# Router and first-expert lead-in: bias matmuls moved earlier, bank and semaphore reassignment around the first row gather

A Trainium2 kernel in raw Bass, reviewed for correctness before it was run.

## The reference

~~~python
import jax
import jax.numpy as jnp
from jax import lax
import numpy as np
D_MODEL = 1024
BATCH = 1
SEQ = 256
DEPTH = 1
RET_HEADS = 4
RET_DK = 64
RET_DV = 128
RET_CHUNK = 128
RET_THETA = 10000.0
MOBA_HEADS = 8
MOBA_DH = 64
MOBA_BLOCK = 256
MOBA_TOPK = 3
MOBA_Q_CHUNK = 16
ROPE_THETA = 500000.0
ROPE_DIM = MOBA_DH // 4
RET_QK_W = RET_HEADS * RET_DK
RET_V_W = RET_HEADS * RET_DV
MOBA_W = MOBA_HEADS * MOBA_DH
D_MIX = RET_V_W + MOBA_W
D_IN = 2 * RET_QK_W + 2 * RET_V_W + 3 * MOBA_W
SPLITS = [int(v) for v in np.cumsum([RET_QK_W, RET_QK_W, RET_V_W, RET_V_W, MOBA_W, MOBA_W])]
N_EXPERTS = 32
TOP_K = 4
D_EXPERT = D_MODEL
SWIGLU_LIMIT = 7.0
SWIGLU_ALPHA = 1.702
MOE_BLOCK = 256
RMS_EPS = 1e-5
GN_EPS = 1e-6
NEG_INF = -1e30
kernel_name = "hybrid_retention_moba_moe_layer"
def rms_norm(x, w):
    xf = x.astype(jnp.float32)
    y = xf * lax.rsqrt(jnp.mean(xf * xf, axis=-1, keepdims=True) + RMS_EPS)
    return (y * w.astype(jnp.float32)).astype(x.dtype)
def rotary(x, pos, rot_dim, theta):
    half = rot_dim // 2
    inv_freq = theta ** (-2.0 * jnp.arange(half, dtype=jnp.float32) / rot_dim)
    ang = pos.astype(jnp.float32)[:, None] * inv_freq[None, :]
    cos = jnp.cos(ang)[None, :, None, :]
    sin = jnp.sin(ang)[None, :, None, :]
    xf = x.astype(jnp.float32)
    x1 = xf[..., :half]
    x2 = xf[..., half:rot_dim]
    out = jnp.concatenate([x1 * cos - x2 * sin, x1 * sin + x2 * cos, xf[..., rot_dim:]], axis=-1)
    return out.astype(x.dtype)
def retention(q, k, v):
    b, s, h, dk = q.shape
    dv = v.shape[-1]
    c = RET_CHUNK
    nc = s // c
    to_chunks = lambda t: t.reshape(b, nc, c, h, t.shape[-1]).transpose(0, 3, 1, 2, 4).astype(jnp.float32)
    qc = to_chunks(q)
    kc = to_chunks(k) * (dk ** -0.5)
    vc = to_chunks(v)
    log_g = jnp.log1p(-jnp.exp2(-5.0 - jnp.arange(h, dtype=jnp.float32)))
    idx = jnp.arange(c, dtype=jnp.float32)
    rel = idx[:, None] - idx[None, :]
    decay = jnp.where(rel >= 0, jnp.exp(log_g[:, None, None] * jnp.maximum(rel, 0.0)), 0.0)
    scores = jnp.einsum("bhcnd,bhcmd->bhcnm", qc, kc) * decay[:, None]
    inner = jnp.einsum("bhcnm,bhcme->bhcne", scores, vc)
    zeta = jnp.exp(log_g[:, None] * (c - 1.0 - idx))
    chunk_state = jnp.einsum("bhcmd,bhcme->bhcde", kc * zeta[:, None, :, None], vc)
    chunk_decay = jnp.exp(log_g * c)[:, None, None]
    def step(r, u):
        return chunk_decay * r + u, r
    _, r_prev = lax.scan(step, jnp.zeros((b, h, dk, dv), jnp.float32), chunk_state.transpose(2, 0, 1, 3, 4))
    r_prev = r_prev.transpose(1, 2, 0, 3, 4)
    xi = jnp.exp(log_g[:, None] * (idx + 1.0))
    cross = jnp.einsum("bhcnd,bhcde->bhcne", qc * xi[:, None, :, None], r_prev)
    return (inner + cross).transpose(0, 2, 3, 1, 4).reshape(b, s, h, dv)
def moba_attention(q, k, v):
    b, h, s, d = q.shape
    nb = -(-s // MOBA_BLOCK)
    sp = nb * MOBA_BLOCK
    pad = [(0, 0), (0, 0), (0, sp - s), (0, 0)]
    q = jnp.pad(q, pad)
    k = jnp.pad(k, pad)
    v = jnp.pad(v, pad)
    kb = k.reshape(b, h, nb, MOBA_BLOCK, d)
    vb = v.reshape(b, h, nb, MOBA_BLOCK, d)
    k_mean = jnp.mean(kb.astype(jnp.float32), axis=3)
    gate = jnp.einsum("bhsd,bhnd->bhsn", q.astype(jnp.float32), k_mean)
    q_blk = jnp.arange(sp) // MOBA_BLOCK
    fully_past = jnp.arange(nb)[None, :] < q_blk[:, None]
    gate = jnp.where(fully_past, gate, NEG_INF)
    k_sel = max(1, min(MOBA_TOPK, nb - 1))
    _, sel = lax.top_k(gate, k_sel)
    nq = sp // MOBA_Q_CHUNK
    qs = q.reshape(b, h, nq, MOBA_Q_CHUNK, d).transpose(2, 0, 1, 3, 4)
    sels = sel.reshape(b, h, nq, MOBA_Q_CHUNK, k_sel).transpose(2, 0, 1, 3, 4)
    gather = jax.vmap(jax.vmap(lambda blocks, ids: blocks[ids]))
    scale = d ** -0.5
    key_in_blk = jnp.arange(MOBA_BLOCK)
    slot_ids = jnp.arange(k_sel)
    def query_chunk(args):
        ci, q_c, sel_c = args
        q0 = ci * MOBA_Q_CHUNK
        blk = q0 // MOBA_BLOCK
        k_own = lax.dynamic_index_in_dim(kb, blk, axis=2, keepdims=False)
        v_own = lax.dynamic_index_in_dim(vb, blk, axis=2, keepdims=False)
        k_g = gather(kb, sel_c)
        v_g = gather(vb, sel_c)
        s_own = jnp.einsum("bhqd,bhld->bhql", q_c, k_own, preferred_element_type=jnp.float32) * scale
        q_in_blk = q0 % MOBA_BLOCK + jnp.arange(MOBA_Q_CHUNK)
        s_own = jnp.where(key_in_blk[None, :] <= q_in_blk[:, None], s_own, NEG_INF)
        s_sel = jnp.einsum("bhqd,bhqkld->bhqkl", q_c, k_g, preferred_element_type=jnp.float32) * scale
        s_sel = jnp.where((slot_ids < blk)[:, None], s_sel, NEG_INF)
        n_sel = k_sel * MOBA_BLOCK
        logits = jnp.concatenate([s_sel.reshape(b, h, MOBA_Q_CHUNK, n_sel), s_own], axis=-1)
        p = jax.nn.softmax(logits, axis=-1)
        p_sel = p[..., :n_sel].reshape(b, h, MOBA_Q_CHUNK, k_sel, MOBA_BLOCK).astype(v.dtype)
        p_own = p[..., n_sel:].astype(v.dtype)
        return (jnp.einsum("bhqkl,bhqkld->bhqd", p_sel, v_g, preferred_element_type=jnp.float32)
                + jnp.einsum("bhql,bhld->bhqd", p_own, v_own, preferred_element_type=jnp.float32))
    out = lax.map(query_chunk, (jnp.arange(nq), qs, sels))
    return out.transpose(1, 2, 0, 3, 4).reshape(b, h, sp, d)[:, :, :s]
def clamped_swiglu(u):
    gate, lin = jnp.split(u, 2, axis=-1)
    gate = jnp.minimum(gate, SWIGLU_LIMIT)
    lin = jnp.clip(lin, -SWIGLU_LIMIT, SWIGLU_LIMIT)
    return gate * jax.nn.sigmoid(SWIGLU_ALPHA * gate) * (lin + 1.0)
def moe_ffn(h, w_router, b_router, w1, b1, w2, b2):
    n, d = h.shape
    logits = jnp.dot(h, w_router, preferred_element_type=jnp.float32) + b_router.astype(jnp.float32)
    top_logit, top_e = lax.top_k(logits, TOP_K)
    gate = jax.nn.softmax(top_logit, axis=-1)
    n_pairs = n * TOP_K
    e_flat = top_e.reshape(n_pairs)
    order = jnp.argsort(e_flat).astype(jnp.int32)
    e_sorted = e_flat[order]
    counts = jnp.bincount(e_flat, length=N_EXPERTS).astype(jnp.int32)
    padded = (counts + MOE_BLOCK - 1) // MOE_BLOCK * MOE_BLOCK
    start = jnp.cumsum(counts) - counts
    pad_end = jnp.cumsum(padded)
    pad_start = pad_end - padded
    dest = pad_start[e_sorted] + jnp.arange(n_pairs, dtype=jnp.int32) - start[e_sorted]
    n_blocks = -(-n_pairs // MOE_BLOCK) + N_EXPERTS
    slot_pair = jnp.full((n_blocks * MOE_BLOCK,), n_pairs, dtype=jnp.int32).at[dest].set(order)
    slot_tok = slot_pair // TOP_K
    slot_gate = jnp.concatenate([gate.reshape(n_pairs), jnp.zeros((1,), gate.dtype)])[slot_pair]
    block_expert = jnp.minimum(
        jnp.searchsorted(pad_end, jnp.arange(n_blocks, dtype=jnp.int32) * MOE_BLOCK, side="right"),
        N_EXPERTS - 1)
    h_pad = jnp.concatenate([h, jnp.zeros((1, d), h.dtype)], axis=0)
    def expert_block(acc, xs):
        tok, g, e = xs
        u = jnp.dot(h_pad[tok], w1[e], preferred_element_type=jnp.float32) + b1[e]
        y = jnp.dot(clamped_swiglu(u).astype(h.dtype), w2[e], preferred_element_type=jnp.float32) + b2[e]
        return acc.at[tok].add(y * g[:, None]), None
    acc, _ = lax.scan(expert_block, jnp.zeros((n + 1, d), jnp.float32),
                      (slot_tok.reshape(n_blocks, MOE_BLOCK), slot_gate.reshape(n_blocks, MOE_BLOCK), block_expert))
    return acc[:n].astype(h.dtype)
def setup_inputs(seed: int = 0) -> dict:
    key = jax.random.key(seed)
    ks = jax.random.split(key, 13)
    f32 = jnp.float32
    nrm = lambda k, shape, scale: jax.random.normal(k, shape, f32) * scale
    return {
        "x": nrm(ks[0], (BATCH, SEQ, D_MODEL), 1.0),
        "norm1_w": 1.0 + nrm(ks[1], (DEPTH, D_MODEL), 0.02),
        "w_in": nrm(ks[2], (DEPTH, D_MODEL, D_IN), D_MODEL ** -0.5),
        "ret_norm_w": 1.0 + nrm(ks[3], (DEPTH, RET_V_W), 0.02),
        "w_out": nrm(ks[4], (DEPTH, D_MIX, D_MODEL), D_MIX ** -0.5),
        "norm2_w": 1.0 + nrm(ks[5], (DEPTH, D_MODEL), 0.02),
        "w_router": nrm(ks[6], (DEPTH, D_MODEL, N_EXPERTS), D_MODEL ** -0.5),
        "b_router": nrm(ks[7], (DEPTH, N_EXPERTS), 0.01),
        "w1": nrm(ks[8], (DEPTH, N_EXPERTS, D_MODEL, 2 * D_EXPERT), D_MODEL ** -0.5),
        "b1": nrm(ks[9], (DEPTH, N_EXPERTS, 2 * D_EXPERT), 0.01),
        "w2": nrm(ks[10], (DEPTH, N_EXPERTS, D_EXPERT, D_MODEL), D_EXPERT ** -0.5),
        "b2": nrm(ks[11], (DEPTH, N_EXPERTS, D_MODEL), 0.01),
        "final_norm_w": 1.0 + nrm(ks[12], (D_MODEL,), 0.02),
    }
def reference(x, norm1_w, w_in, ret_norm_w, w_out, norm2_w, w_router, b_router, w1, b1, w2, b2, final_norm_w):
    b, s, d = x.shape
    pos = jnp.arange(s)
    for i in range(DEPTH):
        h = rms_norm(x, norm1_w[i])
        proj = jnp.dot(h, w_in[i])
        rq, rk, rv, rg, mq, mk, mv = jnp.split(proj, SPLITS, axis=-1)
        rq = rotary(rq.reshape(b, s, RET_HEADS, RET_DK), pos, RET_DK, RET_THETA)
        rk = rotary(rk.reshape(b, s, RET_HEADS, RET_DK), pos, RET_DK, RET_THETA)
        ret = retention(rq, rk, rv.reshape(b, s, RET_HEADS, RET_DV))
        mu = jnp.mean(ret, axis=-1, keepdims=True)
        var = jnp.mean(jnp.square(ret - mu), axis=-1, keepdims=True)
        ret = ((ret - mu) * lax.rsqrt(var + GN_EPS)).reshape(b, s, RET_V_W) * ret_norm_w[i].astype(jnp.float32)
        ret = (jax.nn.silu(rg.astype(jnp.float32)) * ret).astype(x.dtype)
        mq = rotary(mq.reshape(b, s, MOBA_HEADS, MOBA_DH), pos, ROPE_DIM, ROPE_THETA).transpose(0, 2, 1, 3)
        mk = rotary(mk.reshape(b, s, MOBA_HEADS, MOBA_DH), pos, ROPE_DIM, ROPE_THETA).transpose(0, 2, 1, 3)
        mv = mv.reshape(b, s, MOBA_HEADS, MOBA_DH).transpose(0, 2, 1, 3)
        moba = moba_attention(mq, mk, mv).transpose(0, 2, 1, 3).reshape(b, s, MOBA_W).astype(x.dtype)
        x = x + jnp.dot(jnp.concatenate([ret, moba], axis=-1), w_out[i])
        h2 = rms_norm(x, norm2_w[i]).reshape(b * s, d)
        x = x + moe_ffn(h2, w_router[i], b_router[i], w1[i], b1[i], w2[i], b2[i]).reshape(b, s, d)
    return rms_norm(x, final_norm_w)
_drawn_inputs = setup_inputs
def setup_inputs(seed=0):
    import zlib
    import numpy as np
    out = dict(_drawn_inputs(seed))
    spreads = {}
    factors = {'b1': 8.0, 'b2': 8.0, 'final_norm_w': 2.884}
    for name, (base, spread) in spreads.items():
        noise = np.random.default_rng([zlib.crc32(name.encode()), seed]).standard_normal(out[name].shape)
        drawn = base * np.exp(spread * noise) if base else spread * noise
        out[name] = jnp.asarray(drawn.astype(out[name].dtype))
    for name, factor in factors.items():
        out[name] = (out[name] * factor).astype(out[name].dtype)
    return out
~~~

## The kernel before

This version passed the check below.

Parts that the change does not touch are left out, as marked.

~~~python
import concourse.bass as bass
from concourse import mybir
from contextlib import ExitStack
F32 = mybir.dt.float32
BF16 = mybir.dt.bfloat16
I32 = mybir.dt.int32
ALU = mybir.AluOpType
ACT = mybir.ActivationFunctionType
AX = mybir.AxisListType
P = 128
SEQ = 256
T = SEQ // P
D = 1024
C = D // P
RET_HEADS, RET_DK, RET_DV = 4, 64, 128
MOBA_HEADS, MOBA_DH, MOBA_ROPE = 8, 64, 16
D_IN = 3072
E = 32
TOPK = 4
F = 1024
SLOTS = 64
ROUNDS = SEQ // SLOTS
BANK = 512
LIMIT, ALPHA = 7.0, 1.702
RMS_EPS, GN_EPS = 1e-5, 1e-6
SLOTS_1M = 24
SLOT_COLS = 2048
PAIRS = SLOTS_1M // 2
WIN_COLS = SLOT_COLS // C
WIN_CHUNKS = D_IN // WIN_COLS
WOUT_CHUNKS = C // 2
HEAD_CHUNKS = WIN_CHUNKS + WOUT_CHUNKS
W1_CHUNKS = C // 2
W2_CHUNKS = C // 4
STEP_CHUNKS = W1_CHUNKS + W2_CHUNKS
ROUND_CHUNKS = E * STEP_CHUNKS
PEEL = 6
UNROLL = 12
ITERS = (E - PEEL - 2) // UNROLL
TURNS = UNROLL * STEP_CHUNKS // PAIRS
LAST = E - 1
BIAS_STEP, RESID_STEP, READ_STEP = 14, 20, 22
LAST_PARTS = [(0, 2), (2, 3), (3, 4)]
END_HALVES = [(LAST, W1_CHUNKS), (LAST, W1_CHUNKS + 1), (E, 0)]
assert PEEL + ITERS * UNROLL + 2 == E and TURNS * PAIRS == UNROLL * STEP_CHUNKS
SENTINEL = 3.0e38
LT_BANK, LOGIT_BANK = (3, 0), (2, 6)
ROWS0_BANK, TURN0_BANK = (4, 7), (3, 5)
CUTS = {0: (1024, 2048), 1: (2048,), 2: (2048,), 3: (2048,), 4: (1024, 2048), 5: (2048,), 8: (2048,), 10: (2048,)}
MOVED, AHEAD = 3, 3 + PAIRS
QUARTERS = 5
DEAL = 4
WARM_X, WARM_WIN = 26, 12
WIN0_PARTS, X_TURN_AT = [(0, 2), (2, C // 2)], C - 1
DGE_SCRATCH = 1024
RQ, RK, RV, RG, MQ, MK, MV = 0, 256, 512, 1024, 1536, 2048, 2560
CHUNK_COL = [MQ, MK, MQ + 256, MK + 256, MV, MV + 256, RQ, RK, RV, RV + 256, RG, RG + 256]
FIRST_ORDER = [0, 1, 2, 3, 4, 5, 10, 11, 8, 6, 9, 7]
WOUT_ORDER = [2, 3, 0, 1]
PLAIN = 2
COL_PAIRS = (WIN_CHUNKS - PLAIN) // 2
KH = C // 2
P1, P2, P6, P5, P7, P3 = 1, 2, 3, 4, 5, 6
PRODUCTS = 6
OUT_P1, OUT_P7, OUT_P2, OUT_P6, OUT_P3 = (COL_PAIRS * PRODUCTS + n for n in (1, 2, 3, 4, 5))
OUT_S3, OUT_S1, OUT_S2, OUT_S4 = 5, 6, 7, 8
OUT_T = COL_PAIRS + 2
X_BANK, Y_BANK, Z_BANK, W_BANK = 2, 6, 3, 7
S1_SNAP, SQ_SNAP, SZ_SNAP, SU_SNAP = 1, 2, 3, 4
SNAPS = 4
XYZ = [(4, 5, 7), (5, 7, 4), (7, 4, 5), (4, 5, 7), (5, 7, 4)]
T_HOME = [0, 1, 0, 1, 0]
T_SLOT = 15
RAW_SLOT, SUM_SLOT = 12, 23
ROPE_ORDER = [0, 1, 3, 2, 7, 6]
QKT_TILE = {0: 4, 1: 8, 2: 6, 3: 10, 6: 0, 7: 2}
KEPT_PARTS = [("ident", P), ("slot", 2 * SLOTS), ("row", E)]
HEAD_PARTS = [("ret_cos", T * RET_DK), ("ret_sin", T * RET_DK), ("moba_cos", T * MOBA_ROPE), ("moba_sin", T * MOBA_ROPE),
              ("before", P), ("causal", P), ("decay", RET_HEADS * SEQ)]
TAB_COLS = 2 * T * (RET_DK + MOBA_ROPE)
KEPT_COLS = sum(n for _, n in KEPT_PARTS)
HEAD_COLS = sum(n for _, n in HEAD_PARTS)
LATE_PARTS = [("wr", C * E), ("logits", T * (E + TOPK)), ("marked", T * (E + TOPK)), ("expl", T * E), ("brb", E)]
# ... lines 84 to 103 left out
def doubled(j, k):
    return PEEL <= j < PEEL + UNROLL
def turned_half(w, half):
    return w.rearrange("p (i h s) -> p h i s", h=2, s=4)[:, half, :, :]
def cut_count(g, n):
# ... lines 109 to 116 left out
def layer_kernel(nc, x, norm1_w, w_in, ret_norm_w, w_out, norm2_w, w_router, b_router,
# ... lines 118 to 125 left out
    with ctx:
        def sb(name, shape, dt=F32):
            return ctx.enter_context(nc.sbuf_tensor(name, shape, dt))
        def sem(name):
            return ctx.enter_context(nc.semaphore(name))
        ctx.enter_context(nc.allow_non_contiguous_dma(reason="norm weights, one element per partition and tile"))
        PS = ctx.enter_context(nc.psum_tensor("PS", [P, 8 * BANK], F32))
# ... lines 133 to 213 left out
        bsel = work[0:2 * E, 1152:1216]
        bsel0 = work[0:2 * E, 448:512]
        g_sb = work[:, 1280:1792]
        a_sb = work[:, 1792:2304]
# ... lines 218 to 237 left out
        early_used = sem("early_used")
        early_in = {g: sem(f"early_in{g}") for g in CUTS if g != MOVED}
        moved_in = sem("moved_in")
        ahead_in = sem("ahead_in")
        quarter_in = sem("quarter_in")
        x_in = [sem(f"x_in{k}") for k in range(T + 1)]
        cst_in = sem("cst_in")
        ident_in = sem("ident_in")
        n1w_in = sem("n1w_in")
        n1wT_done = sem("n1wT_done")
        win0_in = [sem(f"win0_in{n}") for n in range(len(WIN0_PARTS))]
        small_in = sem("small_in")
        fnw_in = sem("fnw_in")
        warm_w_ready = sem("warm_w_ready")
        warm = sem("warm")
        retw_in = sem("retw_in")
        gated = sem("gated")
        late_in = sem("late_in")
        out_done = sem("out_done")
        sumsq_ready = sem("sumsq_ready")
        var_ready = sem("var_ready")
        std_ready = sem("std_ready")
        rstd_ready = sem("rstd_ready")
        diag_ready = sem("diag_ready")
        ones_ready = sem("ones_ready")
        rb_done = sem("rb_done")
        hn_ready = sem("hn_ready")
        sums_ready = sem("sums_ready")
# ... lines 266 to 316 left out
        gatesT_done = sem("gatesT_done")
        gatesT_ready = sem("gatesT_ready")
        place_ready = sem("place_ready")
        most_ready = sem("most_ready")
        dve_step = sem("dve_step")
        pick_ready = sem("pick_ready")
        pickg_ready = sem("pickg_ready")
        put_done = sem("put_done")
        put_ready = sem("put_ready")
        pick0_ready = sem("pick0_ready")
        prefix0_done = sem("prefix0_done")
        rows0_done = sem("rows0_done")
        rows0_ready = sem("rows0_ready")
        gather0_done = sem("gather0_done")
        rows_done = sem("rows_done")
        rows_ready = sem("rows_ready")
        gather_done = sem("gather_done")
        bsel_ready = sem("bsel_ready")
        bias_done = sem("bias_done")
        gh0_ready = sem("gh0_ready")
        gh_ready = sem("gh_ready")
        gate_ready = sem("gate_ready")
        lin_ready = sem("lin_ready")
        glin_ready = sem("glin_ready")
        sig_ready = sem("sig_ready")
# ... lines 342 to 394 left out
        def _(sp):
# ... lines 396 to 411 left out
            def load_wout(j):
                s, pair = WIN_CHUNKS + j, WOUT_ORDER[j]
                dst = ring[:, s, :].rearrange("p (c n) -> p c n", c=2)
                sp.dma_start(dst, wout_v[:, 2 * pair:2 * pair + 2, :]).then_inc(head_full[s], 16)
            sp.wait_ge(hn_ready, T)
            sp.wait_ge(chunk_used, PLAIN)
            for j in range(WOUT_CHUNKS - 1):
                load_wout(j)
            sp.dma_start(cst[:, P:], consts[:, P:KEPT_COLS]).then_inc(small_in, 16)
            for q in range(C // DEAL):
                sp.dma_start(n2w[:, DEAL * q:DEAL * (q + 1)], norm2_w[0, DEAL * q * P:DEAL * (q + 1) * P]
                             .rearrange("(p s) -> p s", s=DEAL)).then_inc(small_in, 16)
            sp.dma_start(retw, ret_norm_w.broadcast_to([P, 512])).then_inc(retw_in, 16)
            sp.dma_start(brb, b_router.broadcast_to([P, E])).then_inc(small_in, 16)
            sp.dma_start(wr.rearrange("p (q s) n -> p q (s n)", s=DEAL),
                         w_router.rearrange("l (q p s) n -> p (l q) (s n)", p=P, s=DEAL)).then_inc(small_in, 16)
            def w1_half(e, k):
                return w1_v[e, k // 2, :, (k % 2) * 2 * SLOT_COLS:(k % 2 + 1) * 2 * SLOT_COLS]
            def w2_half(e, h):
                return w2_v[e, :, h * 2 * SLOT_COLS:(h + 1) * 2 * SLOT_COLS]
            def load_two(i, j, k):
                e, d = local_expert(i, j), pair_of(j, k)
                dst = ring[:, 2 * d:2 * d + 4, :].rearrange("p a n -> p (a n)")
                src = w1_v[e, k // 2, :, :] if k < W1_CHUNKS else w2_v[e - 1, :, :]
                sp.dma_start(dst, src).then_inc(pair_full[d], 16)
            def load(r, i, j, k):
                e, d = local_expert(i, j), pair_of(j, k)
                dst = ring[:, 2 * d:2 * d + 2, :].rearrange("p a n -> p (a n)")
                if j == E and k == W2_CHUNKS - 1:
                    for part, (a, b) in enumerate(LAST_PARTS):
                        sp.dma_start(dst[:, a * D:b * D], w2_half(e - 1, k)[:, a * D:b * D]).then_inc(last_in[part], 16)
                elif (j, k) in END_HALVES:
                    src = w2_half(e - 1, down_chunk(j, k))
# ... lines 445 to 466 left out
            for g in FIRST_ORDER:
# ... lines 468 to 470 left out
                elif g == 11:
# ... lines 472 to 474 left out
                    for v in range(2):
                        sp.dma_start(b1_sb[v * E:(v + 1) * E, :], b1[0, :, v * F:(v + 1) * F]).then_inc(late_in, 16)
                    sp.dma_start(b2_sb, b2[0, :, :]).then_inc(late_in, 16)
                    sp.wait_ge(gated, T)
                elif g == 8:
# ... lines 480 to 537 left out
                    else:
                        sp.wait_ge(chunk_used, r * ROUND_CHUNKS + i * (UNROLL * STEP_CHUNKS)
                                   + (HEAD_CHUNKS + g - PAIRS + 1))
                    load(r, i, j, k)
            run_experts(sp, step_loads, 0)
            sp.wait_ge(most_ready, 1)
            most_v = sp.value_load(most_i[0:1, 0:1], min_val=0, max_val=SEQ)
            with sp.If(most_v > SLOTS):
                with sp.Fori(1, ROUNDS) as r:
                    run_experts(sp, step_loads, r)
                sp.wait_ge(chunk_used, ROUNDS * ROUND_CHUNKS + HEAD_CHUNKS)
            sp.wait_ge(chunk_used, ROUND_CHUNKS + HEAD_CHUNKS - PAIRS + 1)
            sp.dma_start(fnw, final_norm_w.rearrange("(a n) -> a n", a=1).broadcast_to([P, D])).then_inc(fnw_in, 16)
            for n, (t, half) in enumerate(((0, 0), (0, 1), (1, 1))):
                sp.wait_ge(out_ready, n + 1)
                sp.dma_start(out_v[:, t, half_cols(half)], resid[:, t, half_cols(half)]).then_inc(out_done, 16)
            sp.wait_ge(out_done, 16 * 2 * T)
        @block.scalar
        def _(act):
            act.dma_start(ident, consts[:, 0:P]).then_inc(ident_in, 16)
            act.dma_start(n1_rows, norm1_w.rearrange("l (c p) -> (l c) p", p=P)).then_inc(n1w_in, 16)
            act.wait_ge(warm, 1)
            nc.scalar.activation(stat[:, 63:64], stat[:, 62:63], ACT.Sqrt)
            for t in range(T):
                if t == 0:
# ... lines 563 to 570 left out
            def take_proj(j):
                act.wait_ge(chunk_used, j + 1)
                for t in range(T):
                    ins = nc.scalar.activation(nat_part(t, j), bank(4 + j % 2)[:, t * WIN_COLS:(t + 1) * WIN_COLS],
                                               ACT.Copy, scale=stat[:, 6 + t:7 + t])
                ins.then_inc(nat_ready, 1)
            def snap_s1(p):
                act.wait_ge(product_done, products(p, P1))
                nc.scalar.activation(nat_part(0, first_chunk(p)), bank(XYZ[p][0])[:, 0:WIN_COLS],
                                     ACT.Copy).then_inc(snap_ready, 1)
            def snap_sq(p):
                act.wait_ge(product_done, products(p, P6))
                nc.scalar.activation(nat_part(0, first_chunk(p) + 1), bank(XYZ[p][0])[:, 0:WIN_COLS],
                                     ACT.Copy).then_inc(snap_ready, 1)
            def snap_sz(p):
                act.wait_ge(product_done, products(p, P5))
                nc.scalar.activation(nat_part(1, first_chunk(p)), bank(XYZ[p][2])[:, 0:WIN_COLS],
                                     ACT.Copy).then_inc(snap_ready, 1)
            def snap_su(p):
                act.wait_ge(product_done, products(p, P7))
                nc.scalar.activation(nat_part(1, first_chunk(p) + 1), bank(XYZ[p][0])[:, 0:WIN_COLS],
                                     ACT.Copy).then_inc(snap_ready, 1)
            def take_c21(p):
                act.wait_ge(c22_ready, p + 1)
                act.wait_ge(chunk_used, PLAIN + 2 * p + 2)
                nc.scalar.activation(nat_part(1, first_chunk(p)), bank(XYZ[p][0])[:, 0:WIN_COLS],
                                     ACT.Copy).then_inc(c21_ready, 1)
            def take_qkT(j):
                i = ROPE_ORDER.index(j)
                act.wait_ge(qkT_done, i + 1)
                nc.scalar.activation(qkT[:, QKT_TILE[j]:QKT_TILE[j] + 2, :],
                                     bank(6).rearrange("p (i n) -> p i n", i=2), ACT.Copy).then_inc(qkT_ready, 1)
            def exps(h):
                act.wait_ge(negmax_ready, h + 1)
# ... lines 605 to 610 left out
            def take_probT(h):
# ... lines 612 to 614 left out
                nc.scalar.activation(probT[:, h % 2, :], bank(2 if h % 2 == 0 else 6)[:, 0:3 * P],
                                     ACT.Copy).then_inc(probT_ready, 1)
            def take_pv(g):
                act.wait_ge(pv_done, g + 1)
                nc.scalar.activation(mixT_moba[:, g, :], bank(3)[:, 0:SEQ], ACT.Copy).then_inc(pv_taken, 1)
            def sigmoid_gate(t):
                nc.scalar.activation(gsig[:, t, :], nat[:, t, RG:RG + 512], ACT.Sigmoid).then_inc(siglu_ready, 1)
# ... lines 622 to 689 left out
            nc.scalar.activation(mixT_ret[:, 2:4, :], bank(5).rearrange("p (i n) -> p i n", i=2),
                                 ACT.Copy).then_inc(retT1_ready, 1)
            def square_x2(t, half, ready, n):
                act.wait_ge(x2_ready, ready)
# ... lines 694 to 700 left out
            def take_h2T(t, half, b, done):
                act.wait_ge(h2T_done, done)
                nc.scalar.activation(h2T[:, t, 4 * half:4 * half + 4, :], bank(b).rearrange("p (c n) -> p c n", c=4),
                                     ACT.Copy).then_inc(h2Ta_ready, 1)
            square_x2(0, 0, 1, 0)
            take_h2T(0, 0, 0, 1)
            square_x2(1, 1, 2, 1)
            square_x2(0, 1, 3, 2)
            take_h2T(0, 1, 1, 3)
            std_x2(0)
            take_h2T(1, 1, 4, 2)
            square_x2(1, 0, 5, 3)
            std_x2(1)
            for a in range(2):
                act.wait_ge(rows0_done, a + 1)
                nc.scalar.activation(gx1[0:64, a * SEQ:(a + 1) * SEQ], bank(ROWS0_BANK[a])[0:64, 0:SEQ],
                                     ACT.Copy).then_inc(rows0_ready, 1)
            for t in range(T):
                act.wait_ge(top_ready, t + 1)
                nc.scalar.activation(expl[:, t, :], logits[:, t, 0:E], ACT.Exp,
                                     bias=stat[:, 20 + t:21 + t]).then_inc(topexp_ready, 1)
            def take_rows(n):
                act.wait_ge(sig_ready, n)
                act.wait_ge(glin_ready, n)
                act.wait_ge(rows_done, n)
                nc.scalar.activation(gx, bank(4), ACT.Copy).then_inc(rows_ready, 1)
            act.wait_ge(rows_done, 1)
            nc.scalar.activation(gx1, bank(4), ACT.Copy).then_inc(rows_ready, 1)
            def expert_act(r, i, j):
                n = r * E + local_expert(i, j)
# ... lines 731 to 736 left out
                if j == LAST:
                    act.wait_ge(actT_done, n + 1)
                    nc.scalar.activation(aT_last, bank(4).rearrange("p (c n) -> p c n", c=4), ACT.Copy
                                         ).then_inc(actT_ready, 1)
                    act.wait_ge(chunk_used, down_done(j, n))
                    nc.scalar.activation(y_sb, bank(5), ACT.Copy).then_inc(y_ready, 1)
                    return
                if j == E:
                    nc.scalar.activation(stat[:, 61:62], stat[:, 62:63], ACT.Sqrt)
                    act.wait_ge(chunk_used, down_done(j, n))
                    nc.scalar.activation(y_last, bank(1), ACT.Copy).then_inc(y_ready, 1)
                    return
                if j > 0:
                    act.wait_ge(chunk_used, down_done(j, n))
                    nc.scalar.activation(y_sb, bank(5), ACT.Copy).then_inc(y_ready, 1)
                if j < E:
                    act.wait_ge(actT_done, n + 1)
# ... lines 754 to 777 left out
        def _(dve):
# ... lines 779 to 990 left out
                nc.vector.tensor_tensor(out_t[a], wout_half(2 + a, 1), wout_half(a, 1), ALU.subtract).then_inc(t3_ready, 1)
            for a in range(2):
                dve.wait_ge(t3_ready, COL_PAIRS + a + 1)
                nc.vector.tensor_tensor(wout_half(a, 1), wout_half(a, 1), wout_half(a, 0),
                                        ALU.subtract).then_inc(t1_ready, 1)
            dve.wait_ge(pv_taken, 4)
            nc.vector.tensor_tensor(out_s3, mixT_moba[:, :, 0:P], mixT_moba[:, :, P:],
                                    ALU.subtract).then_inc(sums_ready, 1)
            decay_scores(2)
            decay_scores(3)
            take_c22(4)
            take_c12(4)
            dve.wait_ge(retw_in, 16)
            dve.wait_ge(c11_ready, COL_PAIRS)
            dve.wait_ge(c12_ready, COL_PAIRS)
            nc.vector.tensor_tensor(gate0, nat[:, 0, RG:RG + 512], retw, ALU.mult).then_inc(gated, 1)
            dve.wait_ge(ret_done, RET_HEADS)
            for t in range(T):
                for h in range(RET_HEADS):
                    nc_in = bank(t)[:, h * RET_DV:(h + 1) * RET_DV]
                    ins = nc.vector.bn_stats(bn[:, t * RET_HEADS + h, :], nc_in)
            link(ins)
            for g in range(T * RET_HEADS):
                ins = nc.vector.bn_aggr(gn[:, g, :], bn[:, g, :])
            link(ins)
# ... lines 1016 to 1020 left out
            dve.wait_ge(siglu_ready, 2)
            nc.vector.tensor_tensor(gate1, gate1, retw, ALU.mult).then_inc(gated, 1)
            dve.wait_ge(gated, 2)
            link(nc.vector.tensor_tensor(gate1, gate1, gsig[:, 1, :], ALU.mult))
# ... lines 1025 to 1061 left out
            add_sum(1, 1, Y_BANK).then_inc(sum_taken, 1)
            dve.wait_ge(small_in, 16 * (C // DEAL + 3))
            nc.vector.tensor_tensor(wr, wr, n2w[:, :].unsqueeze(2).broadcast_to([P, C, E]),
                                    ALU.mult).then_inc(wr_ready, 1)
# ... lines 1066 to 1081 left out
            def take_lT(t):
                dve.wait_ge(lT_done, t + 1)
                nc.vector.tensor_copy(lT[:, t, :], bank(LT_BANK[t])[:, 0:P]).then_inc(lT_ready, 1)
            def make_bsel0():
                nc.vector.tensor_copy(bsel0, row_id[0:2 * E, 0:1].broadcast_to([2 * E, SLOTS])
                                      ).then_inc(bsel_ready, 1)
            def make_bsel(e):
                nc.vector.tensor_copy(bsel, row_id[0:2 * E, col(e)].broadcast_to([2 * E, SLOTS])
                                      ).then_inc(bsel_ready, 1)
            def take_logits(t):
                dve.wait_ge(logits_done, t + 1)
# ... lines 1093 to 1149 left out
            def take_gather(n):
                dve.wait_ge(gather_done, n)
                rows = gh1 if isinstance(n, int) and n == 1 else gh
                nc.vector.tensor_tensor(rows.rearrange("p (h c) s -> p h c s", h=2),
                                        bank(4).rearrange("p (c h s) -> p h c s", c=4, h=2),
                                        n2w[:, :].rearrange("p (h c) -> p h c", h=2).unsqueeze(3)
                                        .broadcast_to([P, 2, 4, SLOTS]), ALU.mult).then_inc(gh_ready, 1)
            def take_put(n):
                dve.wait_ge(put_done, n)
# ... lines 1159 to 1162 left out
            def expert_dve(r, i, j):
# ... lines 1164 to 1171 left out
                if j < LAST and not first:
                    dve.wait_ge(bias_done, n + 1)
                    make_bsel(e + 1)
                    dve.wait_ge(rows_done, n)
# ... lines 1176 to 1193 left out
                    take_gather(n + 1)
                take_put(n + 1)
            def softmax(t):
                dve.wait_ge(topexp_ready, t + 1)
                link(nc.vector.scalar_tensor_tensor(gates[:, t, 0:E], marked[:, t, 0:E], SENTINEL, expl[:, t, :],
                                                    ALU.is_equal, ALU.mult))
                link(nc.vector.reduce_sum(stat[:, 24 + t:25 + t], gates[:, t, 0:E], AX.X))
                link(nc.vector.reciprocal(stat[:, 26 + t:27 + t], stat[:, 24 + t:25 + t]))
                link(nc.vector.tensor_scalar(gates[:, t, 0:E], gates[:, t, 0:E], stat[:, 26 + t:27 + t], None, ALU.mult))
            def take_rows0(a):
                dve.wait_ge(rows0_done, a + 1)
                nc.vector.tensor_copy(gx1[64:P, a * SEQ:(a + 1) * SEQ],
                                      bank(ROWS0_BANK[a])[64:P, 0:SEQ]).then_inc(rows0_ready, 1)
            def take_gather0(half, a):
                c = 4 * half + 2 * a
                return nc.vector.tensor_tensor(gh[:, c:c + 2, :],
                                               bank(TURN0_BANK[a])[:, 0:2 * P].rearrange("p (c h s) -> p h c s", c=2, h=2)[:, half],
                                               n2w[:, c:c + 2].unsqueeze(2).broadcast_to([P, 2, SLOTS]), ALU.mult)
            take_rows0(0)
            take_rows0(1)
            dve.wait_ge(gather0_done, 1)
            take_gather0(0, 0).then_inc(gh0_ready, 1)
            dve.wait_ge(gather0_done, 2)
            take_gather0(0, 1).then_inc(gh0_ready, 1)
            take_gather0(1, 0).then_inc(gh0_ready, 1)
            take_gather0(1, 1).then_inc(gh_ready, 1)
            dve.wait_ge(bias_done, 1)
            make_bsel(1)
            make_pick(1)
# ... lines 1223 to 1228 left out
            with dve.If(read["dve"] > SLOTS):
                with dve.Fori(1, ROUNDS) as r:
# ... lines 1231 to 1234 left out
                    dve.wait_ge(place_ready, r)
                    dve.wait_ge(bias_done, r * E)
                    make_pick(0)
                    make_bsel(0)
                    take_gather(r * E)
                    run_experts(dve, expert_dve, r)
                dve.wait_ge(combined, 4 * ROUNDS * E)
            def final_reciprocal(t):
                dve.wait_ge(std_ready, 4 + t)
                nc.vector.reciprocal(stat[:, 6 + t:7 + t], stat[:, 4 + t:5 + t]).then_inc(rstd_ready, 1)
                dve.wait_ge(rstd_ready, 2 + t)
            dve.wait_ge(pick_ready, E)
            dve.wait_ge(fnw_in, 16)
            dve.wait_ge(combined, 4 * E - 1)
            nc.vector.tensor_tensor(resid[:, 1, half_cols(0)], bank(6), fnw[:, half_cols(0)],
                                    ALU.mult).then_inc(fnw_mixed, 1)
            final_reciprocal(0)
            for half in range(2):
                cols = half_cols(half)
                nc.vector.scalar_tensor_tensor(resid[:, 0, cols], bank(2 + half), stat[:, 6:7], fnw[:, cols],
                                               ALU.mult, ALU.mult).then_inc(out_ready, 1)
            final_reciprocal(1)
            nc.vector.scalar_tensor_tensor(resid[:, 1, half_cols(1)], bank(7), stat[:, 7:8], fnw[:, half_cols(1)],
                                           ALU.mult, ALU.mult).then_inc(out_ready, 1)
        @block.tensor
        def _(pe):
            mm = nc.tensor.matmul
            def keep_warm(times):
                for _ in range(times):
                    mm(bank(5)[:, 0:P], ones_w[:, :], ones_w[:, :], start=True, stop=True)
            pe.wait_ge(warm_w_ready, 1)
            keep_warm(WARM_X)
# ... lines 1267 to 1278 left out
            def project_part(j, t, c0, c1):
                w = ring[:, j, :].rearrange("p (c n) -> p c n", c=C)
                for c in range(c0, c1):
                    last = mm(bank(4 + j % 2)[:, t * WIN_COLS:(t + 1) * WIN_COLS], hT[:, t, c, :], w[:, c, :],
                              start=(c == 0), stop=(c == C - 1))
                return last
# ... lines 1285 to 1289 left out
            def project_first():
# ... lines 1291 to 1304 left out
                pe.wait_ge(diag_ready, 1)
                mm(bank(7)[:, 0:SEQ], ones_f, rstd_diag, start=True, stop=True).then_inc(rb_done, 1)
                project_part(0, 1, C // 2, C).then_inc(chunk_used, 1)
            def product(b, tokens, w, first):
# ... lines 1309 to 1328 left out
            def product6(p):
                pe.wait_ge(sums_ready, 2)
                pe.wait_ge(t2_ready, p + 1)
                pe.wait_ge(snap_ready, snaps(p, S1_SNAP))
                product(XYZ[p][0], tok_sum[:, 1], t_part(p, 0), False).then_inc(product_done, 1)
            def product5(p):
                pe.wait_ge(t1_ready, p + 1)
# ... lines 1336 to 1338 left out
            def product7(p):
                pe.wait_ge(sums_ready, 3)
                pe.wait_ge(t3_ready, p + 1)
                pe.wait_ge(snap_ready, snaps(p, SQ_SNAP))
                product(XYZ[p][0], tok_sum[:, 2], t_part(p, 1), False).then_inc(product_done, 1)
            def product3(p):
                pe.wait_ge(sums_ready, 4)
                pe.wait_ge(head_full[first_chunk(p) + 1], 16)
                pe.wait_ge(snap_ready, snaps(p, SZ_SNAP))
                product(XYZ[p][2], tok_sum[:, 3], win_half(first_chunk(p) + 1, 1), False).then_inc(product_done, 1)
            def product4(p):
                pe.wait_ge(t4_ready, p + 1)
                pe.wait_ge(snap_ready, snaps(p, SU_SNAP))
                product(XYZ[p][0], hn[:, 1, KH:C, :], win_half(first_chunk(p), 1), False).then_inc(chunk_used, 2)
            def transpose_qk(j, odd_heads):
                i = ROPE_ORDER.index(j)
# ... lines 1355 to 1364 left out
            def scores(g):
# ... lines 1366 to 1373 left out
                for h in pair:
                    q, k = qkT[rows[h % 2], 4 + h // 2, :], qkT[rows[h % 2], 8 + h // 2, :]
                    mm(bank(h % 2)[:, P:3 * P], q[:, P:SEQ], k, start=True, stop=True).then_inc(score_done, 1)
            def transpose_prob(g, turned):
                for h in (2 * g, 2 * g + 1):
# ... lines 1379 to 1523 left out
            pe.wait_ge(sum_taken, 1)
            wout_product(X_BANK, out_a11, out_t, False).then_inc(product_done, 1)
            def bias_half(half, sel, b0=0, start=True):
                for v in range(2):
                    last = mm(bank(b0 + v)[64 * half:64 * half + 64, :], sel[v * E:(v + 1) * E, :],
                              turned_half(b1_sb[v * E:(v + 1) * E, :], half), start=start, stop=False)
                return last
            def bias(n, b0=0, start=True):
                pe.wait_ge(bsel_ready, n + 1)
                bias_half(0, bsel, b0, start)
                bias_half(1, bsel, b0, start).then_inc(bias_done, 1)
            def transpose_x2(t, out, c0, c1, ready):
                pe.wait_ge(x2_ready, ready)
# ... lines 1537 to 1539 left out
            def logits_part(t, c0, c1):
                for c in range(c0, c1):
                    g = c % 4
                    last = mm(bank(LT_BANK[t])[g * E:(g + 1) * E, 0:P], wr[:, c, :], h2T[:, t, c, :],
                              start=((c >= 4) == (t == 1)), stop=((c < 4) == (t == 1)))
                return last
            def turn_logits(t):
                pe.wait_ge(lT_ready, t + 1)
                mm(bank(LOGIT_BANK[t])[:, 0:E], lT[:, t, :], row_id, start=True, stop=True).then_inc(logits_done, 1)
            def gather0_rows(t, a):
                for half in range(2):
                    last = mm(bank(ROWS0_BANK[a])[64 * half:64 * half + 64, 0:SEQ], pick[:, t, :],
                              resid[:, t, half * BANK + a * SEQ:half * BANK + (a + 1) * SEQ],
                              start=(t == 0), stop=(t == T - 1))
                return last
            def bias0_part(a):
                for half in range(2):
                    for v in range(2):
                        part = turned_half(b1_sb[v * E:(v + 1) * E, :], half)[:, a * SEQ // DEAL:(a + 1) * SEQ // DEAL, :]
                        last = mm(bank(v)[64 * half:64 * half + 64, a * SEQ:(a + 1) * SEQ], bsel0[v * E:(v + 1) * E, :],
                                  part, start=(a == 0), stop=False, skip_group_check=True)
                return last
            def turn_rows0(a):
                gx_v = gx1.rearrange("p (i s) -> p s i", s=DEAL)
                for s in range(2):
                    last = nc.tensor.transpose(bank(TURN0_BANK[a])[:, s * P:(s + 1) * P], gx_v[:, 2 * a + s, :], ident)
                last.then_inc(gather0_done, 1)
            transpose_x2(0, bank(0), 0, 4, 1)
            pe.wait_ge(sums_ready, OUT_S4)
            pe.wait_ge(sum_taken, 3)
            wout_product(W_BANK, out_a12, b22, False).then_inc(product_done, 1)
            transpose_x2(1, bank(4), 4, 8, 2)
            transpose_x2(0, bank(1), 4, 8, 3)
            pe.wait_ge(t4_ready, OUT_T)
            wout_product(Y_BANK, out_a22, b21, False, 0, 1)
            pe.wait_ge(wr_ready, 1)
            pe.wait_ge(h2Ta_ready, 2)
            logits_part(0, 0, 8).then_inc(lT_done, 1)
            wout_product(Y_BANK, out_a22, b21, False, 1, 2)
            turn_logits(0)
            wout_product(Y_BANK, out_a22, b21, False, 2, 4).then_inc(chunk_used, 2)
            pe.wait_ge(h2Ta_ready, 3)
            logits_part(1, 4, 8)
            pe.wait_ge(member_ready, 1)
            mm(bank(2)[:, 0:E], before_w[:, :], member[:, 0, :], start=True, stop=True).then_inc(prefix0_done, 1)
            transpose_x2(1, bank(5), 0, 2, 4)
            transpose_x2(1, bank(7), 2, 4, 5)
            pe.wait_ge(h2T1b_ready, 1)
            logits_part(1, 0, 2)
            pe.wait_ge(h2T1b_ready, 2)
            logits_part(1, 2, 4).then_inc(lT_done, 1)
            turn_logits(1)
            pe.wait_ge(pick0_ready, 1)
            for a in range(2):
                gather0_rows(0, a)
            pe.wait_ge(member_ready, T)
            mm(bank(2)[:, E:2 * E], ones_w[:, :], member[:, 0, :], start=True, stop=False)
            mm(bank(2)[:, E:2 * E], before_w[:, :], member[:, 1, :], start=False, stop=True)
            mm(bank(2)[:, 2 * E:3 * E], ones_w[:, :], member[:, 0, :], start=True, stop=False)
            mm(bank(2)[:, 2 * E:3 * E], ones_w[:, :], member[:, 1, :], start=False, stop=True).then_inc(prefix_done, 1)
            pe.wait_ge(late_in, 48)
            pe.wait_ge(bsel_ready, 1)
            bias0_part(0)
            pe.wait_ge(pick_ready, 1)
            for a in range(2):
                gather0_rows(1, a).then_inc(rows0_done, 1)
            bias0_part(1).then_inc(bias_done, 1)
            pe.wait_ge(rows0_ready, 4)
            for a in range(2):
                turn_rows0(a)
            def put_transposes(n, out):
                pe.wait_ge(pickg_ready, n)
                for t in range(T):
                    last = nc.tensor.transpose(out[:, t * P:(t + 1) * P], pickg[:, t, :], ident)
                last.then_inc(put_done, 1)
            def gather_rows(n):
                pe.wait_ge(pick_ready, n + 1)
                for t in range(T):
                    for half in range(2):
                        last = mm(bank(4)[64 * half:64 * half + 64, :], pick[:, t, :], resid[:, t, half_cols(half)],
                                  start=(t == 0), stop=(t == T - 1))
                last.then_inc(rows_done, 1)
            def turn_rows(n):
                pe.wait_ge(rows_ready, n)
                rows = gx1 if isinstance(n, int) and n == 1 else gx
                gx_v = rows.rearrange("p (i s) -> p s i", s=DEAL)
                for c in range(4):
                    last = nc.tensor.transpose(bank(4)[:, c * P:(c + 1) * P], gx_v[:, c, :], ident)
                last.then_inc(gather_done, 1)
            def combine(put, y, tiles, start=False):
                for t in tiles:
                    for half in range(2):
                        rows = slice(64 * half, 64 * half + 64)
                        last = mm(bank(2 + 4 * t + half), put[rows, t * P:(t + 1) * P], y[rows, :],
                                  start=start, stop=False, skip_group_check=True)
                        last.then_inc(combined, 1)
            def wait_early(r, g):
# ... lines 1637 to 1726 left out
            def end_step(r, i):
# ... lines 1728 to 1733 left out
                for part, (c0, c1) in enumerate(LAST_PARTS):
                    pe.wait_ge(last_in[part], 16 * (r + 1))
                    last = down_part(E, 1, c0, c1, aT_last, bank(1))
                last.then_inc(chunk_used, 1)
# ... lines 1738 to 1802 left out
def constants():
# ... lines 1804 to 1814 left out
    part["slot"] = np.tile(np.arange(1, SLOTS + 1), (P, 2))
# ... lines 1816 to 1824 left out
_INS = ["x", "norm1_w", "w_in", "ret_norm_w", "w_out", "norm2_w", "w_router", "b_router",
        "w1", "b1", "w2", "b2", "final_norm_w"]
def kernel(**inputs):
# ... lines 1828 to 1832 left out
    for name, a in [(n, inputs[n]) for n in _INS] + [("consts", constants())]:
        a = np.ascontiguousarray(a)
        arrays[f"in_{name}"] = a
        args.append(nc.dram_tensor(f"in_{name}", a.shape, mybir.dt.from_np(a.dtype), kind="ExternalInput").ap())
    args.append(nc.dram_tensor("out_0", (1, SEQ, D), F32, kind="ExternalOutput").ap())
# ... lines 1838 to 1841 left out
~~~

## The change

The change fills idle tensor-engine time between the output projection and the first expert. The first expert's bias matmuls are cut by row half and placed between the logits, prefix and gather matmuls, and the second logits tile moves to bank 3 so that banks 0 and 1 are free for them. One row transpose moves behind the first slice of the last output product. The hand-over of the gathered rows gets one semaphore per column half so that turning can start sooner, and the two norm-weight loads share one semaphore.

~~~diff
--- before.py
+++ after.py
@@ -43,9 +43,9 @@
 LAST_PARTS = [(0, 2), (2, 3), (3, 4)]
 END_HALVES = [(LAST, W1_CHUNKS), (LAST, W1_CHUNKS + 1), (E, 0)]
 assert PEEL + ITERS * UNROLL + 2 == E and TURNS * PAIRS == UNROLL * STEP_CHUNKS
 SENTINEL = 3.0e38
-LT_BANK, LOGIT_BANK = (3, 0), (2, 6)
+LT_BANK, LOGIT_BANK = (3, 3), (2, 6)
 ROWS0_BANK, TURN0_BANK = (4, 7), (3, 5)
 CUTS = {0: (1024, 2048), 1: (2048,), 2: (2048,), 3: (2048,), 4: (1024, 2048), 5: (2048,), 8: (2048,), 10: (2048,)}
 MOVED, AHEAD = 3, 3 + PAIRS
 QUARTERS = 5
@@ -246,12 +246,11 @@
         n1w_in = sem("n1w_in")
         n1wT_done = sem("n1wT_done")
         win0_in = [sem(f"win0_in{n}") for n in range(len(WIN0_PARTS))]
         small_in = sem("small_in")
-        fnw_in = sem("fnw_in")
         warm_w_ready = sem("warm_w_ready")
         warm = sem("warm")
-        retw_in = sem("retw_in")
+        norm_rows_in = sem("norm_rows_in")
         gated = sem("gated")
         late_in = sem("late_in")
         out_done = sem("out_done")
         sumsq_ready = sem("sumsq_ready")
@@ -325,9 +324,9 @@
         put_ready = sem("put_ready")
         pick0_ready = sem("pick0_ready")
         prefix0_done = sem("prefix0_done")
         rows0_done = sem("rows0_done")
-        rows0_ready = sem("rows0_ready")
+        rows0_ready = [sem(f"rows0_ready{a}") for a in range(2)]
         gather0_done = sem("gather0_done")
         rows_done = sem("rows_done")
         rows_ready = sem("rows_ready")
         gather_done = sem("gather_done")
@@ -420,9 +419,9 @@
             sp.dma_start(cst[:, P:], consts[:, P:KEPT_COLS]).then_inc(small_in, 16)
             for q in range(C // DEAL):
                 sp.dma_start(n2w[:, DEAL * q:DEAL * (q + 1)], norm2_w[0, DEAL * q * P:DEAL * (q + 1) * P]
                              .rearrange("(p s) -> p s", s=DEAL)).then_inc(small_in, 16)
-            sp.dma_start(retw, ret_norm_w.broadcast_to([P, 512])).then_inc(retw_in, 16)
+            sp.dma_start(retw, ret_norm_w.broadcast_to([P, 512])).then_inc(norm_rows_in, 16)
             sp.dma_start(brb, b_router.broadcast_to([P, E])).then_inc(small_in, 16)
             sp.dma_start(wr.rearrange("p (q s) n -> p q (s n)", s=DEAL),
                          w_router.rearrange("l (q p s) n -> p (l q) (s n)", p=P, s=DEAL)).then_inc(small_in, 16)
             def w1_half(e, k):
@@ -546,9 +545,9 @@
                 with sp.Fori(1, ROUNDS) as r:
                     run_experts(sp, step_loads, r)
                 sp.wait_ge(chunk_used, ROUNDS * ROUND_CHUNKS + HEAD_CHUNKS)
             sp.wait_ge(chunk_used, ROUND_CHUNKS + HEAD_CHUNKS - PAIRS + 1)
-            sp.dma_start(fnw, final_norm_w.rearrange("(a n) -> a n", a=1).broadcast_to([P, D])).then_inc(fnw_in, 16)
+            sp.dma_start(fnw, final_norm_w.rearrange("(a n) -> a n", a=1).broadcast_to([P, D])).then_inc(norm_rows_in, 16)
             for n, (t, half) in enumerate(((0, 0), (0, 1), (1, 1))):
                 sp.wait_ge(out_ready, n + 1)
                 sp.dma_start(out_v[:, t, half_cols(half)], resid[:, t, half_cols(half)]).then_inc(out_done, 16)
             sp.wait_ge(out_done, 16 * 2 * T)
@@ -713,9 +712,9 @@
             std_x2(1)
             for a in range(2):
                 act.wait_ge(rows0_done, a + 1)
                 nc.scalar.activation(gx1[0:64, a * SEQ:(a + 1) * SEQ], bank(ROWS0_BANK[a])[0:64, 0:SEQ],
-                                     ACT.Copy).then_inc(rows0_ready, 1)
+                                     ACT.Copy).then_inc(rows0_ready[a], 1)
             for t in range(T):
                 act.wait_ge(top_ready, t + 1)
                 nc.scalar.activation(expl[:, t, :], logits[:, t, 0:E], ACT.Exp,
                                      bias=stat[:, 20 + t:21 + t]).then_inc(topexp_ready, 1)
@@ -999,9 +998,9 @@
             decay_scores(2)
             decay_scores(3)
             take_c22(4)
             take_c12(4)
-            dve.wait_ge(retw_in, 16)
+            dve.wait_ge(norm_rows_in, 16)
             dve.wait_ge(c11_ready, COL_PAIRS)
             dve.wait_ge(c12_ready, COL_PAIRS)
             nc.vector.tensor_tensor(gate0, nat[:, 0, RG:RG + 512], retw, ALU.mult).then_inc(gated, 1)
             dve.wait_ge(ret_done, RET_HEADS)
@@ -1202,9 +1201,9 @@
                 link(nc.vector.tensor_scalar(gates[:, t, 0:E], gates[:, t, 0:E], stat[:, 26 + t:27 + t], None, ALU.mult))
             def take_rows0(a):
                 dve.wait_ge(rows0_done, a + 1)
                 nc.vector.tensor_copy(gx1[64:P, a * SEQ:(a + 1) * SEQ],
-                                      bank(ROWS0_BANK[a])[64:P, 0:SEQ]).then_inc(rows0_ready, 1)
+                                      bank(ROWS0_BANK[a])[64:P, 0:SEQ]).then_inc(rows0_ready[a], 1)
             def take_gather0(half, a):
                 c = 4 * half + 2 * a
                 return nc.vector.tensor_tensor(gh[:, c:c + 2, :],
                                                bank(TURN0_BANK[a])[:, 0:2 * P].rearrange("p (c h s) -> p h c s", c=2, h=2)[:, half],
@@ -1243,9 +1242,9 @@
                 dve.wait_ge(std_ready, 4 + t)
                 nc.vector.reciprocal(stat[:, 6 + t:7 + t], stat[:, 4 + t:5 + t]).then_inc(rstd_ready, 1)
                 dve.wait_ge(rstd_ready, 2 + t)
             dve.wait_ge(pick_ready, E)
-            dve.wait_ge(fnw_in, 16)
+            dve.wait_ge(norm_rows_in, 32)
             dve.wait_ge(combined, 4 * E - 1)
             nc.vector.tensor_tensor(resid[:, 1, half_cols(0)], bank(6), fnw[:, half_cols(0)],
                                     ALU.mult).then_inc(fnw_mixed, 1)
             final_reciprocal(0)
@@ -1551,14 +1550,13 @@
                     last = mm(bank(ROWS0_BANK[a])[64 * half:64 * half + 64, 0:SEQ], pick[:, t, :],
                               resid[:, t, half * BANK + a * SEQ:half * BANK + (a + 1) * SEQ],
                               start=(t == 0), stop=(t == T - 1))
                 return last
-            def bias0_part(a):
-                for half in range(2):
-                    for v in range(2):
-                        part = turned_half(b1_sb[v * E:(v + 1) * E, :], half)[:, a * SEQ // DEAL:(a + 1) * SEQ // DEAL, :]
-                        last = mm(bank(v)[64 * half:64 * half + 64, a * SEQ:(a + 1) * SEQ], bsel0[v * E:(v + 1) * E, :],
-                                  part, start=(a == 0), stop=False, skip_group_check=True)
+            def bias0_part(a, half):
+                for v in range(2):
+                    part = turned_half(b1_sb[v * E:(v + 1) * E, :], half)[:, a * SEQ // DEAL:(a + 1) * SEQ // DEAL, :]
+                    last = mm(bank(v)[64 * half:64 * half + 64, a * SEQ:(a + 1) * SEQ], bsel0[v * E:(v + 1) * E, :],
+                              part, start=(a == 0), stop=False, skip_group_check=True)
                 return last
             def turn_rows0(a):
                 gx_v = gx1.rearrange("p (i s) -> p s i", s=DEAL)
                 for s in range(2):
@@ -1568,11 +1566,11 @@
             pe.wait_ge(sums_ready, OUT_S4)
             pe.wait_ge(sum_taken, 3)
             wout_product(W_BANK, out_a12, b22, False).then_inc(product_done, 1)
             transpose_x2(1, bank(4), 4, 8, 2)
-            transpose_x2(0, bank(1), 4, 8, 3)
             pe.wait_ge(t4_ready, OUT_T)
             wout_product(Y_BANK, out_a22, b21, False, 0, 1)
+            transpose_x2(0, bank(1), 4, 8, 3)
             pe.wait_ge(wr_ready, 1)
             pe.wait_ge(h2Ta_ready, 2)
             logits_part(0, 0, 8).then_inc(lT_done, 1)
             wout_product(Y_BANK, out_a22, b21, False, 1, 2)
@@ -1587,26 +1585,28 @@
             pe.wait_ge(h2T1b_ready, 1)
             logits_part(1, 0, 2)
             pe.wait_ge(h2T1b_ready, 2)
             logits_part(1, 2, 4).then_inc(lT_done, 1)
+            pe.wait_ge(late_in, 48)
+            pe.wait_ge(bsel_ready, 1)
+            bias0_part(0, 0)
             turn_logits(1)
             pe.wait_ge(pick0_ready, 1)
             for a in range(2):
                 gather0_rows(0, a)
+            bias0_part(0, 1)
             pe.wait_ge(member_ready, T)
             mm(bank(2)[:, E:2 * E], ones_w[:, :], member[:, 0, :], start=True, stop=False)
             mm(bank(2)[:, E:2 * E], before_w[:, :], member[:, 1, :], start=False, stop=True)
             mm(bank(2)[:, 2 * E:3 * E], ones_w[:, :], member[:, 0, :], start=True, stop=False)
             mm(bank(2)[:, 2 * E:3 * E], ones_w[:, :], member[:, 1, :], start=False, stop=True).then_inc(prefix_done, 1)
-            pe.wait_ge(late_in, 48)
-            pe.wait_ge(bsel_ready, 1)
-            bias0_part(0)
+            bias0_part(1, 0)
+            bias0_part(1, 1).then_inc(bias_done, 1)
             pe.wait_ge(pick_ready, 1)
             for a in range(2):
                 gather0_rows(1, a).then_inc(rows0_done, 1)
-            bias0_part(1).then_inc(bias_done, 1)
-            pe.wait_ge(rows0_ready, 4)
             for a in range(2):
+                pe.wait_ge(rows0_ready[a], 2)
                 turn_rows0(a)
             def put_transposes(n, out):
                 pe.wait_ge(pickg_ready, n)
                 for t in range(T):
~~~

## The check

The check is the build for the chip, then a run in the instruction-level simulator with its race detector on. The run must end, and the outputs must be finite and agree with the reference within bounds. The ways it can end:

A. it passes
B. a data race: two accesses to the same memory (SBUF, PSUM or DRAM) that nothing orders, a PSUM bank conflict among them
C. a semaphore race: a wait that different increments can meet, or an increment or clear that is not ordered with a wait and can change what the wait sees
D. deadlock or hang: instructions wait on each other for ever, whether the build finds the cycle, the simulator stops, or the run times out
E. NaN or inf turns up in an output or on the way
F. wrong values: finite, but they differ from the reference by more than the check allows
G. a read of memory that was never written or still holds another tile's data, or an access out of bounds
H. the build refuses the kernel: no space, an operand or instruction that the hardware rules do not allow, or a check of the builder such as low-precision accumulation
I. the chip stops the program with an error

## The review, before the run

**Hand-over of the gathered rows (least trusted).**
- Writers of `gx1`: for each `a`, ACT copies `gx1[0:64, a * SEQ:(a + 1) * SEQ]` and DVE copies `gx1[64:P, a * SEQ:(a + 1) * SEQ]`. Both now increment `rows0_ready[a]`. So `a = 0` covers columns 0..255 and `a = 1` covers columns 256..511.
- Reader: PE runs `pe.wait_ge(rows0_ready[a], 2)` and then `turn_rows0(a)`. The count is right, since each semaphore gets one increment from ACT and one from DVE.
- The ranges do not match. `gx_v = gx1.rearrange("p (i s) -> p s i", s=DEAL)` with `DEAL = 4` maps column `4*i + s` to `[s, i]`, with `i` in 0..127.
- `gx_v[:, 2 * a + s, :]` is therefore every fourth column over all 512. `turn_rows0(0)` reads columns 0, 4, ..., 508 and 1, 5, ..., 509. Half of each transpose's input lies in 256..511, which the `a = 1` copies write.
- Before the change, `rows0_ready >= 4` covered all four copies. Now only `rows0_ready[0]` has been waited on when `turn_rows0(0)` issues, and nothing else on PE follows the second pair of copies.
- Timing makes it real. `rows0_done` reaches 1 after `gather0_rows(1, 0)`, so the `a = 0` copies can overlap `gather0_rows(1, 1)`. The `a = 1` copies can start only at `rows0_done >= 2`, about when PE reaches the transposes.
- PE's read of `gx1[:, 256:512]` and the ACT and DVE writes are unordered. The detector should report this. Without it, stale values would enter `gh` for expert 0.

**Bank 3 for both logits tiles.** `logits_part(1, 4, 8)` now writes the bank that `take_lT(0)` reads. `turn_logits(0)` waits `lT_ready >= 1` earlier in PE order, so the read is finished. `turn_rows0(0)` writes bank 3 after `turn_logits(1)` waited `lT_ready >= 2`. Start flags fall on the first matmul of each quadrant `g`. Safe.

**Banks 0 and 1 for early bias.** Their last readers are `take_h2T(0, 0, 0, 1)` and `take_h2T(0, 1, 1, 3)`. PE has waited `h2Ta_ready >= 3` before `bias0_part(0, 0)`. Safe on the code shown.

**Accumulation flags of the split bias.** `half` selects quadrants 0-1 or 2-3. Each `a = 0` call starts its own quadrants, and `a = 1` writes disjoint columns whose bits are clear, so it overwrites. The PSUM page of the Trainium skill allows this. Safe.

**Earlier `bias_done`.** It still follows all eight bias matmuls. DVE then rewrites `bsel`, not `bsel0`. Safe.

**Earlier waits on `late_in` and `bsel_ready`.** They now precede `turn_logits(1)`. This would hang only if DVE called `make_bsel0()` after `take_logits(1)`. The call is not shown; the separate `bsel0` buffer suggests that it is early. The `late_in` loads depend on nothing PE does later, as far as shown. Small residual risk.

**Moved transpose.** The first Y slice now precedes the `x2_ready >= 3` wait, but `sum_taken >= 3` and `t4_ready` still guard it. The add that raises `x2_ready` to 3 should read bank 7, while the slice writes bank 6. The waits swap order only on PE, with no visible cycle.

**`norm_rows_in`.** There are two SP loads of 16 each and DVE waits at 16 and 32. The second load is issued after `sp.wait_ge(gated, T)` and the `chunk_used` wait, both downstream of DVE's first wait. The 16 can only come from `retw`. Safe.

**Shapes, dtypes, space.** These are unchanged apart from one-for-one slicing.

If columns 256..511 of `gx1` had never been written, NaN could show up as well, but the unordered access exists either way.

Chances: A 4%, B 83%, C 1%, D 5%, E 2%, F 2%, G 2%, H 1%, I 0%.

Forecast: B

## The result

The version failed with a data race.

~~~text
RaceCondition: Single-core race (core 0)
READ(work) without proper synchronization with prior op WRITE(work) which is DVE instruction #256, but this READ is only synchronized with DVE instructions through #255.
Prior Instruction I-2334 : DVE TensorCopy wait:S[rows0_done]>=2 out=[dt.float32@work_set+279424:[[4352, 64], [1, 256]]] in=[dt.float32@PS_set+265728:[[4096, 64], [1, 256]]]  update:S[rows0_ready1]++1
Current Instruction I-4499 :  PE Matmult wait:S[rows0_ready0]>=2 out=[dt.float32@PS_set+1536:[[4096, 128], [1, 128]]] in=[dt.float32@cst_set:[[288, 128], [1, 128]], dt.float32@work_set+640:[[4352, 128], [4, 128]]] start_tensor_calc=True stop_tensor_calc=True is_transpose=True tile_size=(128, 128) tile_position=(0, 0) 
~~~

## The repair

A later version passed the same check. Against the failing version:

~~~diff
--- before.py
+++ after.py
@@ -1541,32 +1541,33 @@
                     g = c % 4
                     last = mm(bank(LT_BANK[t])[g * E:(g + 1) * E, 0:P], wr[:, c, :], h2T[:, t, c, :],
                               start=((c >= 4) == (t == 1)), stop=((c < 4) == (t == 1)))
                 return last
             def turn_logits(t):
                 pe.wait_ge(lT_ready, t + 1)
                 mm(bank(LOGIT_BANK[t])[:, 0:E], lT[:, t, :], row_id, start=True, stop=True).then_inc(logits_done, 1)
             def gather0_rows(t, a):
                 for half in range(2):
+                    x2_cols = resid[:, t, half_cols(half)].rearrange("p (i s) -> p i s", s=DEAL)
                     last = mm(bank(ROWS0_BANK[a])[64 * half:64 * half + 64, 0:SEQ], pick[:, t, :],
-                              resid[:, t, half * BANK + a * SEQ:half * BANK + (a + 1) * SEQ],
+                              x2_cols[:, :, 2 * a:2 * a + 2],
                               start=(t == 0), stop=(t == T - 1))
                 return last
             def bias0_part(a, half):
                 for v in range(2):
                     part = turned_half(b1_sb[v * E:(v + 1) * E, :], half)[:, a * SEQ // DEAL:(a + 1) * SEQ // DEAL, :]
                     last = mm(bank(v)[64 * half:64 * half + 64, a * SEQ:(a + 1) * SEQ], bsel0[v * E:(v + 1) * E, :],
                               part, start=(a == 0), stop=False, skip_group_check=True)
                 return last
             def turn_rows0(a):
-                gx_v = gx1.rearrange("p (i s) -> p s i", s=DEAL)
+                gx_v = gx1[:, a * SEQ:(a + 1) * SEQ].rearrange("p (i s) -> p s i", s=2)
                 for s in range(2):
-                    last = nc.tensor.transpose(bank(TURN0_BANK[a])[:, s * P:(s + 1) * P], gx_v[:, 2 * a + s, :], ident)
+                    last = nc.tensor.transpose(bank(TURN0_BANK[a])[:, s * P:(s + 1) * P], gx_v[:, s, :], ident)
                 last.then_inc(gather0_done, 1)
             transpose_x2(0, bank(0), 0, 4, 1)
             pe.wait_ge(sums_ready, OUT_S4)
             pe.wait_ge(sum_taken, 3)
             wout_product(W_BANK, out_a12, b22, False).then_inc(product_done, 1)
             transpose_x2(1, bank(4), 4, 8, 2)
             pe.wait_ge(t4_ready, OUT_T)
             wout_product(Y_BANK, out_a22, b21, False, 0, 1)
             transpose_x2(0, bank(1), 4, 8, 3)
~~~

## Which parts matter

Each of these was run through the same check:

- only the part of the repair at lines 1550 to 1551 (from `last = mm(bank(ROWS0_BANK[a])[64 * half:64 * half + 64, 0:SEQ], pick[:`) of the failing version: failed with a data race, as before
- only the part of the repair at lines 1561 to 1563 (from `gx_v = gx1.rearrange("p (i s) -> p s i", s=DEAL)`) of the failing version: gave wrong values ("output 0 (1, 256, 1024): relative error 1.251e-01 (under 2e-2 is asked for); farthest at (0, 43, 790): 1.2432652711868286 for -5.38864803314209")

## Why

**The fault.** The change splits one semaphore into `rows0_ready[0]` and `rows0_ready[1]`, one per column half of `gx1`. The reader does not read by column half.

Writers, for each `a`: ACT copies `gx1[0:64, a * SEQ:(a + 1) * SEQ]` and DVE copies `gx1[64:P, a * SEQ:(a + 1) * SEQ]`. The `a = 0` copies fill columns 0..255 and the `a = 1` copies fill 256..511.

Reader: `turn_rows0(a)` views the buffer as `gx1.rearrange("p (i s) -> p s i", s=DEAL)` and takes `gx_v[:, 2 * a + s, :]`. With `DEAL = 4` that is columns `4*i + 2*a + s` for `i` in 0..127. For `a = 0, s = 0` it is 0, 4, ..., 508. From `i = 64` on, these columns belong to the `a = 1` copies.

The old code waited `rows0_ready` at 4, which covered all four copies. The new code issues `turn_rows0(0)` after `pe.wait_ge(rows0_ready[a], 2)` with `a = 0`, which covers two.

**The message, decoded.**
- The DVE write starts at 279424 = 64 * 4352 + 896, with 256 columns. It is partitions 64..127, work columns 896..1151.
- Its input is at 265728 = 64 * 4096 + 7 * 512, which is bank 7, `ROWS0_BANK[1]`. So this is `take_rows0(1)`.
- The PE read starts at work column 640 with step 4 and count 128. Its output at 1536 = 3 * 512 is bank 3, `TURN0_BANK[0]`, first slot. So this is `turn_rows0(0)`, `s = 0`.
- If `gx1` starts at work column 640, then 896 is its column 256. The read touches 640 + 4*i, and for `i` in 64..127 that is 896..1148, inside the write.

The order known to the tool ends one DVE instruction too early: "only synchronized with DVE instructions through #255", while the write is #256. The ACT copy for `a = 1` is unordered by the same argument, though the message names only the DVE one. The other transpose of `turn_rows0(0)`, with `s = 1`, has the same overlap. `turn_rows0(1)` also reads columns of both halves, but it is ordered, since PE has by then waited on both semaphores.

**The repair.** It makes the producer's halves match the reader's.
- In `turn_rows0`, the view becomes `gx1[:, a * SEQ:(a + 1) * SEQ].rearrange("p (i s) -> p s i", s=2)`. Every column read now lies in the half that `rows0_ready[a]` covers. This removes the race.
- In `gather0_rows`, the moving operand becomes `x2_cols[:, :, 2 * a:2 * a + 2]`. Column `a*256 + 2*i + s` of `gx1` then holds source column `4*i + 2*a + s`, so each transpose yields the same features as before.

The runs of parts agree. With the gather lines alone the race stayed, because the read still strides over all 512 columns. With the turn lines alone the race was gone but the values were wrong (relative error 1.251e-01): the transposes took source columns `a*256 + 2*i + s` in place of `4*i + 2*a + s`, so the first expert's features were in the wrong order. Both parts are needed, and together they are a cure.

The repair leaves alone the shared bank 3 in `LT_BANK`, `norm_rows_in`, the split bias matmuls and the moved `transpose_x2`. They passed unchanged in the later version.

Waiting for both semaphores before the first `turn_rows0` would also order the accesses, at the cost of the earlier start (not run).

**Not settled.** The run shown stopped at the race report, so it does not show what values the failing version would have produced.

## On a chip

Yes, it could do harm: the Trainium skill's page "Trainium Architecture — The Big Picture" states that the engines run in parallel and are ordered only through semaphores, and calls unsynchronised access to the same memory a real hazard. By the code, the `a = 1` copies come after the `a = 0` copies on the same two engines, so PE can be released just as they begin, and the first expert's rows could then mix in whatever those columns held before. No chip run is shown.

## The review in hindsight

The review forecast B and named the pair of accesses that the tool reported. The deciding step was to write the rearranged view out as column numbers: `4*i + s` over all 512 columns, set against writers that each cover a contiguous 256. It did not stop at the count, where two increments against a wait for 2 looks right, but asked which bytes those two increments cover.

It also closed the neighbouring suspicions with the right results: both logits tiles in bank 3, the early bias in banks 0 and 1, and the 16 and 32 waits on `norm_rows_in` were kept by the version that passed. Its side remark that NaN might show up is not settled by the run.

## What to carry to other kernels

When one semaphore over a whole buffer is split into one per part, compute the exact columns each reader touches, with the rearrange written out as numbers, and compare them with the columns each increment covers. A matching count of increments and waits says nothing about a strided read that crosses the parts. If the reader's stride is changed to fit the parts, change the producer's layout with it: here one side alone either kept the race or gave wrong values.
